# A change to a kernel

A Trainium2 kernel in Tile. Each change is traced through the code before it is run; then its result is given, and at the end why.

## The inputs

From the reference program:

~~~python
D_MODEL = 2048
BATCH = 1
SEQ = 256
DEPTH = 1
MEM_LEN = 256
D_MIX = D_MODEL
POOL_WIDTH = D_MIX // 4
POOL_WINDOWS = (2, 4, 8, 16)
POOL_GROUPS = len(POOL_WINDOWS)
POOL_GROUP_DIM = POOL_WIDTH // POOL_GROUPS
MLA_V_DIM = 128
MLA_HEADS = (D_MIX // 2) // MLA_V_DIM
MLA_NOPE_DIM = 128
MLA_ROPE_DIM = 64
MLA_QK_DIM = MLA_NOPE_DIM + MLA_ROPE_DIM
Q_LORA_RANK = 512
KV_LORA_RANK = 256
X_HEADS = 4
X_WIDTH = D_MIX // 4
X_HEAD_DIM = X_WIDTH // X_HEADS
D_FF = 5632
CONV_WIDTH = 3
ROPE_THETA = 10000.0
NORM_EPS = 1e-6
Q_BLOCK = 128
IN_COLS = POOL_WIDTH + Q_LORA_RANK + KV_LORA_RANK + MLA_ROPE_DIM + X_WIDTH
IN_SPLITS = (
    POOL_WIDTH,
    POOL_WIDTH + Q_LORA_RANK,
    POOL_WIDTH + Q_LORA_RANK + KV_LORA_RANK,
    POOL_WIDTH + Q_LORA_RANK + KV_LORA_RANK + MLA_ROPE_DIM,
)
kernel_name = "hybrid_pool_mla_memxattn_convglu"
_drawn_inputs = setup_inputs
def setup_inputs(seed: int = 0) -> dict:
    key = jax.random.key(seed)
    ks = jax.random.split(key, 24)
    f32 = jnp.float32
    L = DEPTH
    def nrm(k, shape, scale):
        return jax.random.normal(k, shape, f32) * scale
    def gain(k, n):
        return 1.0 + 0.02 * jax.random.normal(k, (L, n), f32)
    return {
        "x": nrm(ks[0], (BATCH, SEQ, D_MODEL), 1.0),
        "mem": nrm(ks[1], (BATCH, MEM_LEN, D_MODEL), 1.0),
        "g_mix": gain(ks[2], D_MODEL),
        "w_in": nrm(ks[3], (L, D_MODEL, IN_COLS), D_MODEL ** -0.5),
        "g_q_lat": gain(ks[4], Q_LORA_RANK),
        "w_q_up": nrm(ks[5], (L, Q_LORA_RANK, MLA_HEADS * MLA_QK_DIM), Q_LORA_RANK ** -0.5),
        "g_kv_lat": gain(ks[6], KV_LORA_RANK),
        "w_kv_up": nrm(ks[7], (L, KV_LORA_RANK, MLA_HEADS * (MLA_NOPE_DIM + MLA_V_DIM)), KV_LORA_RANK ** -0.5),
        "g_q_mla": gain(ks[8], MLA_QK_DIM),
        "g_k_mla": gain(ks[9], MLA_QK_DIM),
        "w_pool": nrm(ks[10], (L, POOL_GROUPS, POOL_GROUP_DIM, POOL_GROUP_DIM), POOL_GROUP_DIM ** -0.5),
        "pool_scale": 1.0 + 0.1 * jax.random.normal(ks[11], (L, POOL_WIDTH), f32),
        "g_mem": gain(ks[12], D_MODEL),
        "w_mem_kv": nrm(ks[13], (L, D_MODEL, 2 * X_WIDTH), D_MODEL ** -0.5),
        "g_q_x": gain(ks[14], X_HEAD_DIM),
        "g_k_x": gain(ks[15], X_HEAD_DIM),
        "w_o": nrm(ks[16], (L, D_MIX, D_MODEL), D_MIX ** -0.5),
        "g_ffn": gain(ks[17], D_MODEL),
        "w_gate": nrm(ks[18], (L, D_MODEL, D_FF), D_MODEL ** -0.5),
        "w_up": nrm(ks[19], (L, D_MODEL, D_FF), D_MODEL ** -0.5),
        "conv_w": nrm(ks[20], (L, CONV_WIDTH, D_FF), CONV_WIDTH ** -0.5),
        "conv_b": nrm(ks[21], (L, D_FF), 0.01),
        "w_down": nrm(ks[22], (L, D_FF, D_MODEL), D_FF ** -0.5),
    }
def setup_inputs(seed=0):
    import zlib
    import numpy as np
    out = dict(_drawn_inputs(seed))
    spreads = {}
    factors = {'g_mix': 5.477,
     'g_q_lat': 8.0,
     'g_kv_lat': 8.0,
     'g_q_mla': 8.0,
     'g_k_mla': 8.0,
     'g_mem': 8.0,
     'g_q_x': 8.0,
     'g_k_x': 8.0,
     'g_ffn': 4.067,
     'conv_b': 26.708}
    for name, (base, spread) in spreads.items():
        noise = np.random.default_rng([zlib.crc32(name.encode()), seed]).standard_normal(out[name].shape)
        drawn = base * np.exp(spread * noise) if base else spread * noise
        out[name] = __import__('jax').numpy.asarray(drawn.astype(out[name].dtype))
    for name, factor in factors.items():
        out[name] = (out[name] * factor).astype(out[name].dtype)
    return out
~~~

## The kernel

This version passes the check below. Parts that the changes do not touch are left out, as marked.

~~~python
import math
from contextlib import ExitStack
import numpy as np
import concourse.bass as bass
import concourse.tile as tile
from concourse import mybir
from concourse._compat import with_exitstack
from concourse.masks import make_causal_mask, make_identity
F32 = mybir.dt.float32
F32R = mybir.dt.float32r
BF16 = mybir.dt.bfloat16
AF = mybir.ActivationFunctionType
ALU = mybir.AluOpType
AX = mybir.AxisListType
P = 128
T = 256
NT = 2
D = 2048
KD = D // P
H = 8
NOPE = 128
ROPE = 64
QK = NOPE + ROPE
QR = 512
KVR = 256
XH = 4
XD = 128
DFF = 5632
KF = DFF // P
M = 256
EPS = 1e-6
WINDOWS = (2, 4, 8, 16)
STG = 2048
HS = 1024
NN = 512
PAIRS = KF // 2
KIND = "pSSSsSSSSSsSSSSSSSSSpp"
ORDER = (0, 1, 15, 2, 3, 16, 4, 5, 21, 17, 6, 7, 18, 8, 9, 19, 10, 11, 20, 12, 13, 14)
AWAY = (15, 16, 17, 18, 19, 20)
SEVEN = tuple(j for j, k in zip(ORDER, KIND) if k != "p")
SUMMED = tuple((c, j) for c in range(2) for j, k in zip(ORDER, KIND) if k == "S")
VEC = [
    ("g_mix", KD), ("g_ffn", KD), ("g_q_lat", QR // P), ("g_kv_lat", KVR // P),
    ("gq_nope", 1), ("gk_nope", 1), ("g_q_x", 1), ("g_k_x", 1), ("pool_scale", 4),
    ("cw0", KF), ("cw1", KF), ("cw2", KF), ("conv_b", KF),
]
VOFF = {}
_o = 0
for _n, _w in VEC:
    VOFF[_n] = _o
    _o += _w
NVEC = _o
TAB = {"cos": (0, NT * 32), "sin": (64, NT * 32), "gq": (128, 64), "gk": (192, 64), "edge": (256, 64)}
NTAB = 320
@with_exitstack
def layer(ctx, tc, xT_d, xn_d, memT_d, vec_d, tab_d, w_z_d, w_mqkr_d, w_q_d, w_kv_d, w_mem_d, w_pool_d, w_o_d,
          w_g_d, w_u_d, w_dn_d, out_d):
    nc = tc.nc
    const = ctx.enter_context(tc.tile_pool(name="const", bufs=1))
    stage = ctx.enter_context(tc.tile_pool(name="stage", bufs=1))
    psm = ctx.enter_context(tc.tile_pool(name="psm", bufs=4, space=bass.MemoryType.PSUM))
    psa = ctx.enter_context(tc.tile_pool(name="psa", bufs=4, space=bass.MemoryType.PSUM))
    uid = [0]
    def nm(s):
        uid[0] += 1
        return f"{s}_{uid[0]}"
    def ps_main():
        return psm.tile([P, 512], F32, tag="m", name=nm("psm"))
    def ps_aux():
        return psa.tile([P, 512], F32, tag="a", name=nm("psa"))
    def load_w(src, n, cut=STG, kept=False):
        raw = stage.tile([P, STG], F32, tag="wr", name=nm("wr"), bufs=3)
        for c in range(0, n, cut):
            keep(nc.sync.dma_start(raw[:, c:min(n, c + cut)], src[:, c:min(n, c + cut)]), kept)
        return raw[:]
    def keep(ins, on=True):
        return tc.keep_in_program_order(ins) if on else ins
    def split_w(raw, o, n, cut=HS, kept=False, shift=0):
        hi = stage.tile([P, HS + 64], F32R, tag="wh", name=nm("wh"), bufs=4)[:, shift:shift + HS]
        lo = stage.tile([P, HS + 64], F32R, tag="wl", name=nm("wl"), bufs=4)[:, shift:shift + HS]
        for c in range(0, n, cut):
            e = min(n, c + cut)
            keep(nc.scalar.copy(hi[:, c:e], raw[:, o + c:o + e]), kept)
            keep(nc.vector.tensor_tensor(lo[:, c:e], raw[:, o + c:o + e], hi[:, c:e].bitcast(F32), op=ALU.subtract),
                 kept)
        return hi, lo
    def two(act, k):
        if callable(act):
            return act(k)[:, 0], act(k)[:, 1]
        return act[:, k, 0:T], act[:, k, T:2 * T]
    def rounds(act, k, low):
        m = act(k)
        h, l = (m[:, 0], m[:, 1]) if len(m.shape) == 3 else (m[:, 0:T], m[:, T:2 * T])
        return (h,) if low else (h, l)
    def gemm_t(ps, raw, o, act, ks, first=True, last=True, between=None):
        ks = list(ks)
        nk = HS // P
        cs = range(0, len(ks), nk)
        for c in cs:
            kc = ks[c:c + nk]
            parts = split_w(raw, o + c * P, len(kc) * P, shift=16 if c // nk % 2 else 48)
            lows = (False, True) if c // nk % 2 == 0 else (True, False)
            for low in lows:
                for i, k in enumerate(kc):
                    for a, m in enumerate(rounds(act, k, low)):
                        nc.tensor.matmul(ps, parts[low][:, i * P:(i + 1) * P], m,
                                         start=first and c + i + a == 0 and not low,
                                         stop=last and c == cs[-1] and i == len(kc) - 1 and low == lows[1],
                                         skip_group_check=True)
            if between is not None and c == 0:
                between()
    def gemm_z(ps, raw, act, between, low_first):
        nk = HS // P
        parts = [split_w(raw, c * HS, HS, shift=16 if c else 48) for c in range(KD // nk)]
        for low in ((True, False) if low_first else (False, True)):
            for k in range(KD):
                i = k % nk
                for a, m in enumerate(rounds(act, k, low)):
                    keep(nc.tensor.matmul(ps, parts[k // nk][low][:, i * P:(i + 1) * P], m,
                                          start=k + a == 0 and low == low_first,
                                          stop=k == KD - 1 and low != low_first, skip_group_check=True))
            if low == low_first:
                between()
    def gemm_pair(pss, raws, act, between=None):
        nk = HS // P
        for s, (ps, raw) in enumerate(zip(pss, raws)):
# ... lines 127 to 129 left out
            for low in ((False, True) if s == 0 else (True, False)):
                for k in range(KD):
                    i = k % nk
                    for a, m in enumerate(rounds(act, k, low)):
                        nc.tensor.matmul(ps, parts[k // nk][low][:, i * P:(i + 1) * P], m,
                                         start=k + a == 0 and low == (s == 1), stop=k == KD - 1 and low == (s == 0),
                                         skip_group_check=True)
    def gemm_n(pss, hi, lo, act, k0, first, last, kept=False, by_span=False):
        nk, n = hi.shape[1], hi.shape[2]
        nj = len(pss[0])
# ... lines 140 to 143 left out
        for i in range(nk):
            for tt, j in order:
# ... lines 146 to 149 left out
                keep(nc.tensor.matmul(ps, xh, lo[:, i, o], start=False, stop=last and i == nk - 1), kept)
    def split_act(dst, src, scale=None, kept=False):
        h, l = (dst[:, 0], dst[:, 1]) if len(dst.shape) == 3 else (dst[:, 0:T], dst[:, T:2 * T])
        if scale is None:
            nc.scalar.copy(h, src)
            nc.vector.tensor_tensor(l, src, h.bitcast(F32), op=ALU.subtract)
        else:
            keep(nc.scalar.activation(h, src, AF.Copy, scale=scale), kept)
            keep(nc.vector.scalar_tensor_tensor(l, src, scale, h.bitcast(F32), op0=ALU.mult, op1=ALU.subtract), kept)
    vec = const.tile([P, NVEC + KD], F32, name="vec")[:, :NVEC]
    def v(name, i=0):
        o = VOFF[name] + i
        return vec[:, o:o + 1]
    eps = const.tile([P, 1], F32, name="eps")
    nc.vector.memset(eps[:], EPS)
    def rsqrt_(dst, src, scale):
        nc.scalar.activation(dst, src, AF.Sqrt, bias=eps[:], scale=scale)
        nc.vector.reciprocal(dst, dst)
    big = ctx.enter_context(tc.tile_pool(name="big", bufs=1))
    mix = ExitStack()
    mp = mix.enter_context(tc.tile_pool(name="mix", bufs=1))
    identf = mp.tile([P, P], F32, name="identf")
    identb = mp.tile([P, P], BF16, name="identb")
    cmask = mp.tile([P, P], BF16, name="cmask")
    ones = mp.tile([P, P], F32, name="ones")
    nc.vector.memset(ones[:], 1.0)
    x0 = mp.tile([P, 64 + KD * T], F32, tag="x", name="x0")
    xT = x0[:, 64:].rearrange("p (k t) -> p k t", t=T)
    small = mp.tile([P, 192], F32, name="small")
    so = [0]
    def sm(n):
        o = so[0]
        so[0] += n
        return small[:, o:o + n]
    def tok():
        return mp.tile([P, 512], F32, tag="tok", name=nm("tok"), bufs=3)
    def s4():
        return mp.tile([P, 4, T], F32, tag="s4", name=nm("s4"), bufs=2)
    class SumSq:
        def __init__(self):
            self.acc = mp.tile([P, 2, T], F32, tag="ssacc", name=nm("ssacc"), bufs=1)
            self.first = True
        def add(self, ch):
            sq = s4()
            keep(nc.scalar.activation(sq[:], ch, AF.Square))
            if self.first:
                keep(nc.vector.tensor_tensor(self.acc[:], sq[:, 0:2, :], sq[:, 2:4, :], op=ALU.add))
            else:
                for h in (0, 2):
                    keep(nc.vector.tensor_tensor(self.acc[:], self.acc[:], sq[:, h:h + 2, :], op=ALU.add))
            self.first = False
        def done(self):
            nc.vector.tensor_tensor(self.acc[:, 0, :], self.acc[:, 0, :], self.acc[:, 1, :], op=ALU.add)
            return self.acc[:, 0, :]
    def col_sums(ps, src):
        for tt in range(NT):
            nc.tensor.matmul(ps[:, tt:tt + 1], src[:, tt * P:(tt + 1) * P], ones[:, 0:1], start=True, stop=True)
    def head_sq(dst, src):
        sq = mp.tile([P, 512], F32, tag="hsq", name=nm("hsq"), bufs=2)
        s3 = sq[:, :src.shape[1] * src.shape[2]].rearrange("p (h d) -> p h d", h=src.shape[1])
        nc.scalar.activation(s3, src, AF.Square)
        nc.vector.tensor_reduce(dst, s3, axis=AX.X, op=ALU.add)
    def to_features(dst, src, tt, n, scale=None, eng=None, bank=ps_aux):
        ps = bank()
        for i in range(n):
            nc.tensor.transpose(ps[:, i * P:(i + 1) * P], src[:, i * P:(i + 1) * P], identf[:])
        d = dst[:, :, tt * P:(tt + 1) * P]
        p3 = ps[:, :n * P].rearrange("p (i t) -> p i t", t=P)
        if scale is not None:
            nc.scalar.activation(d, p3, AF.Copy, scale=scale)
        elif eng == "v":
            nc.vector.tensor_copy(d, p3)
        else:
            nc.scalar.copy(d, p3)
    KB = 12
    mgs = [big.tile([P, 2, n, T], F32R, tag=t, name="mg") for n, t in ((KB, "act"), (KD - KB, "act2"))]
    def mg(k):
        return mgs[k // KB][:, :, k % KB, :]
    xgs = [mp.tile([P, n, 2 * T], F32R, tag=t, name="xg") for n, t in ((KB, "cat"), (KD - KB, "xgt"))]
    def xg(k):
        return xgs[k // KB][:, k % KB, :]
    def xg2(k):
        return xg(k).rearrange("p (a t) -> p a t", a=2)
    raw0 = stage.tile([P, STG], F32, tag="wr", name=nm("wr"), bufs=3)[:]
# ... lines 234 to 241 left out
    warm = const.tile([P, 1], F32, name="warm")
    nc.scalar.activation(warm[:], eps[:], AF.Sqrt)
    ps = ps_aux()
    for _ in range(10):
        nc.tensor.matmul(ps[:, 0:P], ones[:], ones[:], start=True, stop=True)
    def mem_parts(a, b):
        for j in range(a, b):
            o = 64 - KD + j
            split_act(mg(j), xT[:, j, :], x0[:, o:o + 1], True)
    mv = mp.tile([P, NT, XH, XD], F32, name="mv")
    mqT = mp.tile([P, XH, T], F32, name="mqT")
    mkT = mp.tile([P, XH, M], F32, name="mkT")
    fmk, rm = sm(NT * XH), sm(2)
    ms = SumSq()
    def x_parts(a, b):
        for j in range(a, b):
            split_act(xg(j), xT[:, j, :], v("g_mix", j), True)
# ... lines 259 to 263 left out
        raw = raw0 if c == 0 else load_w(w_mem_d[c], STG, HS if c == 1 else STG)
# ... lines 265 to 280 left out
    ps = ps_aux()
    col_sums(ps, ms.done())
    rsqrt_(rm, ps[:, 0:2], 1.0 / D)
    def mem_key(tt):
        t = tok()
        t3 = t[:].rearrange("p (h d) -> p h d", d=XD)
        f = fmk[:, tt * XH:(tt + 1) * XH]
        nc.scalar.activation(t[:], pss_m[tt][0], AF.Copy, scale=rm[:, tt:tt + 1])
        head_sq(f, t3)
        rsqrt_(f, f, 1.0 / XD)
        nc.vector.tensor_tensor(t3, t3, f.unsqueeze(2).to_broadcast([P, XH, XD]), op=ALU.mult)
        to_features(mkT, t, tt, XH, None, "v", ps_main)
    def mem_val(tt):
        nc.scalar.activation(mv[:, tt], pss_m[tt][1].rearrange("p (h d) -> p h d", d=XD), AF.Copy,
                             scale=rm[:, tt:tt + 1])
    pss_m = pss
    tab = mp.tile([P, NTAB], F32, name="tab")
# ... lines 298 to 301 left out
    rot = mp.tile([P, 2, NT, 4, 32], F32, name="rot")
# ... lines 303 to 313 left out
    def x_load():
        i = len(x_pieces)
        sq = s4()[:].rearrange("p a t -> p (a t)")
        nc.gpsimd.dma_start(sq, xn_d[i // 2][:, (i % 2) * HS:(i % 2 + 1) * HS])
        x_pieces.append(sq)
    def x_square(i):
        sq = x_pieces[i]
        keep(nc.scalar.activation(sq, sq, AF.Square, accum_out=ssq_x[:, i:i + 1]))
    def x_rstd():
        keep(nc.vector.tensor_reduce(rx, ssq_x.rearrange("p (t h) -> p t h", h=2), axis=AX.X, op=ALU.add))
        rsqrt_(rx, rx, 1.0 / D)
        nc.vector.tensor_tensor(rx2, rx, rx, op=ALU.mult)
    NH = 288
    kr = mp.tile([P, NT, ROPE], F32, name="kr")
# ... lines 328 to 331 left out
        raw = load_w(w_mqkr_d[c], 2 * 576)
# ... lines 333 to 346 left out
    rxb = mp.tile([P, T], F32, name="rxb")
    def mq_done():
        x_rstd()
        for tt in range(NT):
            t = tok()
            nc.scalar.copy(t[:, 0:NH], pss[tt][0][:, :NH])
            nc.scalar.copy(t[:, NH:512], pss[tt][1][:, :512 - NH])
            nc.scalar.copy(kr[:, tt, :], pss[tt][1][:, 512 - NH:NH])
            head_sq(fmq3[:, tt], t[:].rearrange("p (h d) -> p h d", d=XD))
            nc.vector.tensor_scalar(fmq3[:, tt], fmq3[:, tt], rx2[:, tt:tt + 1], None, op0=ALU.mult)
# ... lines 357 to 362 left out
        for tt in range(NT):
            nc.vector.tensor_scalar(dx[:, tt * P:(tt + 1) * P], identf[:], rx[:, tt:tt + 1], None, op0=ALU.mult)
        ps = ps_aux()
        nc.tensor.matmul(ps[:, 0:T], ones[:], dx[:, 0:T], start=True, stop=True)
        nc.scalar.copy(rxb[:], ps[:, 0:T])
    class Head:
        def __init__(self, scores, spans, f, v_of, dst):
            self.scores, self.spans, self.f, self.v_of, self.dst = scores, spans, f, v_of, dst
            self.blocks = [(k, i) for k in range(2) for i, (a, b) in enumerate(spans) if b - a > k * P]
        def score(self):
            ps = ps_aux()
            self.scores(ps)
            p = self.p = mp.tile([P, 512], F32, tag="p", name=nm("p"), bufs=2)
            st = mp.tile([P, 8], F32, tag="st", name=nm("st"), bufs=4)
            n = len(self.spans)
            for i, (a, b) in enumerate(self.spans):
                nc.vector.tensor_reduce(st[:, i:i + 1], ps[:, a:b], axis=AX.X, op=ALU.max, negate=True)
            nc.vector.tensor_tensor(st[:, 2:2 + n], st[:, 0:n], self.f, op=ALU.mult)
            for i, (a, b) in enumerate(self.spans):
# ... lines 382 to 386 left out
        def turn(self):
            tp = ps_aux()
            for x, (k, i) in enumerate(self.blocks):
                a = self.spans[i][0]
                keep(nc.tensor.transpose(tp[:, x * P:(x + 1) * P], self.p[:, a + k * P:a + (k + 1) * P], identf[:]))
            self.pT = mp.tile([P, 512], F32, tag="pT", name=nm("pT"), bufs=2)
            nb = len(self.blocks) * P
            nc.scalar.copy(self.pT[:, :nb], tp[:, :nb])
        def values(self):
            nb = len(self.blocks) * P
            o = ps_aux()
            keep(nc.tensor.matmul(o[:, 0:T], self.v_of(0), self.pT[:, 0:T], start=True, stop=False,
                                  skip_group_check=True))
            keep(nc.tensor.matmul(o[:, 2 * T - nb:T] if nb < 2 * T else o[:, 0:T], self.v_of(1), self.pT[:, T:nb],
                                  start=False, stop=True, skip_group_check=True))
            split_act(self.dst, o[:, 0:T])
    def mem_head(h):
        def scores(ps):
            for tt in range(NT):
                keep(nc.tensor.matmul(ps[:, tt * M:(tt + 1) * M], mqT[:, h, tt * P:(tt + 1) * P], mkT[:, h, :],
                                      start=True, stop=True))
        return Head(scores, ((0, M), (M, 2 * M)), fmq3[:, :, h], lambda k: mv[:, k, h, :], catm[:, h, :])
    catm = mp.tile([P, XH, 2 * T], F32R, name="catm")
    mem_heads = [mem_head(h) for h in range(XH)]
    beside = {1: ((0, 0), (1, 0)), 2: ((0, 1),), 3: ((0, 2), (2, 0), (1, 1)), 4: ((1, 2), (3, 0), (2, 1)),
              5: ((2, 2), (3, 1)), 6: ((3, 2),)}
    def mem_steps(m):
        if m == 0:
            mq_done()
        for h, step in beside.get(m, ()):
            (mem_heads[h].score, mem_heads[h].turn, mem_heads[h].values)[step]()
        if m == 6:
            latent_scales()
    dp = ctx.enter_context(tc.tile_pool(name="dram", bufs=1, space=bass.MemoryType.DRAM))
    tsum = dp.tile([P, len(SUMMED), STG], F32, name="tsum")
    def job_place():
        return fp.tile([P, STG], F32, tag="wj", name=nm("wj"), bufs=2)[:]
    def job_load(i, raw):
        keep(nc.gpsimd.dma_start(raw, w_dn_d[SUMMED[i]]))
        return i, raw
    def job_sums(i, raw):
        r = raw.rearrange("p (b n) -> p b n", n=NN)
        for d, a, b in ((1, 0, 1), (0, 2, 0), (2, 2, 1), (3, 3, 2)):
            keep(nc.vector.tensor_tensor(r[:, d], r[:, a], r[:, b], op=ALU.subtract))
        for h in range(2):
            keep(nc.gpsimd.dma_start(tsum[:, i, h * HS:(h + 1) * HS], raw[:, h * HS:(h + 1) * HS]))
    MID = 4
    wa = big.tile([P, 3, STG], F32, tag="act", name="wa")
    wb = big.tile([P, STG], F32, tag="act2", name="wb")
    mid = []
    def mid_jobs(m):
        if m in (2, 3):
            for i in (2 * m - 4, 2 * m - 3):
                mid.append(job_load(i, wa[:, i, :] if i < 3 else wb[:]))
        if m > 2:
            job_sums(*mid.pop(0))
    zl = mp.tile([P, 6, 2 * T], F32R, tag="zl", name="zl")
    zs = mp.tile([P, 2, T], F32, name="zs")
    x1n = mp.tile([P, 64 + NT * D], F32, tag="x", name="x1n")[:, 64:].rearrange("p (t d) -> p t d", d=D)
    for m in range(6):
        raw = load_w(w_z_d[m], STG)
        if m in (1, 3):
            keep(nc.sync.dma_start(x1n[:, m // 2, :], xn_d[m // 2]))
        ps = ps_main()[:, 0:T]
        gemm_z(ps, raw, xg, lambda: mem_steps(m), m % 2 == 1)
        a = zs[:, m // 4, :]
        if m % 4 == 0:
            nc.scalar.activation(a, ps, AF.Square)
        else:
            t = mp.tile([P, T], F32, tag="zsq", name=nm("zsq"), bufs=2)
            nc.scalar.activation(t[:], ps, AF.Square)
            nc.vector.tensor_tensor(a, a, t[:], op=ALU.add)
        split_act(zl[:, m, :], ps, v("g_q_lat", m) if m < 4 else v("g_kv_lat", m - 4))
        mid_jobs(m)
    sl, sl2 = sm(4), sm(4)
    def latent_scales():
        ps = ps_aux()
        for i in range(2):
            col_sums(ps[:, 2 * i:2 * i + 2], zs[:, i, :])
        for i in range(2):
            o = slice(2 * i, 2 * i + 2)
            nc.vector.tensor_tensor(sl[:, o], ps[:, o], rx2, op=ALU.mult)
            rsqrt_(sl[:, o], sl[:, o], 1.0 / (QR if i == 0 else KVR))
            nc.vector.tensor_tensor(sl[:, o], sl[:, o], rx, op=ALU.mult)
        nc.vector.tensor_tensor(sl2, sl, sl, op=ALU.mult)
    sq_, skv, sq2, skv2 = sl[:, 0:2], sl[:, 2:4], sl2[:, 0:2], sl2[:, 2:4]
    zp = mp.tile([P, 4, T], F32, name="zp")
    wp = mp.tile([P, 4 * P], F32, name="wp")
    def pool_in(g):
        raw = load_w(w_z_d[6 + g], STG)
        ps = ps_main()[:, 0:T]
        gemm_z(ps, raw, xg, lambda: mem_steps(6 + g), False) if g == 0 else gemm_t(ps, raw, 0, xg, range(KD))
        nc.vector.tensor_tensor(zp[:, g, :], ps, rxb[:], op=ALU.mult)
    def pool_mix():
        nc.scalar.dma_start(wp[:], w_pool_d)
        cur, w = zp, 1
        for g in range(4):
            nxt = s4()
            nc.vector.tensor_copy(nxt[:, g:4, 0:w], cur[:, g:4, 0:w])
            nc.vector.tensor_tensor(nxt[:, g:4, w:T], cur[:, g:4, w:T], cur[:, g:4, 0:T - w], op=ALU.add)
            cur = nxt
            w *= 2
            s = cur[:, g, :]
            e = TAB["edge"][0] + 16 * g
            nc.vector.tensor_tensor(s[:, 0:16], s[:, 0:16], tab[:, e:e + 16], op=ALU.mult)
            nc.vector.scalar_tensor_tensor(zp[:, g, :], s, 1.0 / w, zp[:, g, :], op0=ALU.mult, op1=ALU.subtract)
    def pool_out():
        for a in range(2):
            ps = ps_aux()
            for g in (2 * a, 2 * a + 1):
                keep(nc.tensor.matmul(ps[:, (g % 2) * T:(g % 2 + 1) * T], wp[:, g * P:(g + 1) * P], zp[:, g, :],
                                      start=True, stop=True))
            for g in (2 * a, 2 * a + 1):
                split_act(cat[:, g, :], ps[:, (g % 2) * T:(g % 2 + 1) * T], v("pool_scale", g))
    qkv = big.tile([P, 24, T], F32, tag="act", name="qkv")
    qnT, knT, krT, qrT = qkv[:, 0:8], qkv[:, 8:16], qkv[:, 16:24], mqT
    nc.gpsimd.memset(krT, 0.0)
    vv = big.tile([P, 8, T], F32, tag="act2", name="vv")[:].rearrange("p a t -> p (a t)").rearrange("p (t h d) -> p t h d", t=NT, h=H)
    ssq = sm(2 * NT * H)
    ssq_n = ssq[:, 0:16].rearrange("p (t h) -> p t h", h=H)
    ssq_r = ssq[:, 16:32].rearrange("p (t h) -> p t h", h=H)
    def rotate(dst, src, s, tt, nh):
        x1, x2 = src[:, :, 0:32], src[:, :, 32:64]
        r = [rot[:, s, tt, i, :].unsqueeze(1).to_broadcast([P, nh, 32]) for i in range(4)]
        tt_ = mp.tile([P, 512], F32, tag="hsq", name=nm("rt"), bufs=2)
        t = tt_[:, :nh * 64].rearrange("p (a h d) -> p a h d", a=2, h=nh)
        for a, b, (ra, rb), op, o in ((x1, x2, (r[0], r[1]), ALU.subtract, 0), (x2, x1, (r[2], r[3]), ALU.add, 32)):
            nc.vector.tensor_tensor(t[:, 0], a, ra, op=ALU.mult)
            nc.vector.tensor_tensor(t[:, 1], b, rb, op=ALU.mult)
            nc.vector.tensor_tensor(dst[:, :, o:o + 32], t[:, 0], t[:, 1], op=op)
    def q_up(n):
        raw = load_w(w_q_d[n], STG)
        pss = [[ps_main()[:]] for _ in range(NT)]
        for i in range(2):
            hi, lo = split_w(raw, i * HS, HS)
            gemm_n(pss, hi.rearrange("p (k n) -> p k n", n=512), lo.rearrange("p (k n) -> p k n", n=512),
                   zl, 2 * i, i == 0, i == 1)
        for tt in range(NT):
            ps = pss[tt][0]
            t = tok()
            if n < 2:
                nc.scalar.copy(t[:], ps)
                head_sq(ssq_n[:, tt, 4 * n:4 * n + 4], t[:].rearrange("p (h d) -> p h d", d=NOPE))
                to_features(qnT[:, 4 * n:4 * n + 4], t, tt, 4, gqk[:, 0:1])
            else:
                t1 = tok()
                nc.scalar.copy(t1[:], ps)
                p3 = t1[:].rearrange("p (h d) -> p h d", d=ROPE)
                head_sq(ssq_r[:, tt, :], p3)
                rotate(t[:].rearrange("p (h d) -> p h d", d=ROPE), p3, 0, tt, H)
                to_features(qrT, t, tt, 4)
    sskr, fk, fkn, fkr = sm(NT), sm(NT * H), sm(NT * H), sm(NT * H)
    krr = mp.tile([P, NT, 1, ROPE], F32, name="krr")
# ... lines 540 to 543 left out
    def kv_up(n):
        raw = load_w(w_kv_d[n], STG)
        for h in range(2):
            pss = [[ps_main()[:]] for _ in range(NT)]
            hi, lo = split_w(raw, h * HS, HS)
            gemm_n(pss, hi.rearrange("p (k n) -> p k n", n=512), lo.rearrange("p (k n) -> p k n", n=512),
                   zl, 4, True, True)
            for tt in range(NT):
                ps = pss[tt][0]
                p3 = ps.rearrange("p (h d) -> p h d", d=128)
                if n == 1:
                    nc.scalar.activation(vv[:, tt, 4 * h:4 * h + 4, :], p3, AF.Copy, scale=skv[:, tt:tt + 1])
                    continue
                t = tok()
                t3 = t[:].rearrange("p (h d) -> p h d", d=NOPE)
                o = slice(tt * H + 4 * h, tt * H + 4 * h + 4)
                nc.scalar.copy(t[:], ps)
                head_sq(fk[:, o], t3)
                nc.vector.tensor_scalar(fk[:, o], fk[:, o], skv2[:, tt:tt + 1], sskr[:, tt:tt + 1],
                                        op0=ALU.mult, op1=ALU.add)
                rsqrt_(fk[:, o], fk[:, o], 1.0 / QK)
                nc.vector.tensor_scalar(fkn[:, o], fk[:, o], skv[:, tt:tt + 1], None, op0=ALU.mult)
                nc.vector.tensor_scalar(fkr[:, o], fk[:, o], rx[:, tt:tt + 1], None, op0=ALU.mult)
                nc.vector.tensor_tensor(t3, t3, fkn[:, o].unsqueeze(2).to_broadcast([P, 4, NOPE]), op=ALU.mult)
                to_features(knT[:, 4 * h:4 * h + 4], t, tt, 4, None, "v")
    pool_in(0)
    mid_jobs(6)
    q_up(2)
    pool_in(1)
    kv_up(0)
    pool_in(2)
    q_up(0)
    pool_in(3)
    cat = mp.tile([P, KB, 2 * T], F32R, tag="cat", name="cat")
    pool_mix()
    q_up(1)
    fq = sm(NT * H)
    fq3 = fq.rearrange("p (t h) -> p t h", h=H)
    nc.vector.tensor_tensor(fq, ssq[:, 0:16], ssq[:, 16:32], op=ALU.add)
    for tt in range(NT):
        nc.vector.tensor_scalar(fq3[:, tt], fq3[:, tt], sq2[:, tt:tt + 1], None, op0=ALU.mult)
    rsqrt_(fq, fq, 1.0 / QK)
    for tt in range(NT):
        nc.vector.tensor_scalar(fq3[:, tt], fq3[:, tt], sq_[:, tt:tt + 1], 1.0 / math.sqrt(QK),
                                op0=ALU.mult, op1=ALU.mult)
    kv_up(1)
    def rope_keys():
        for tt in range(NT):
            t = tok()
            nc.vector.tensor_tensor(t[:].rearrange("p (h d) -> p h d", d=ROPE), krr[:, tt].to_broadcast([P, H, ROPE]),
                                    fkr[:, tt * H:(tt + 1) * H].unsqueeze(2).to_broadcast([P, H, ROPE]), op=ALU.mult)
            ps = ps_aux()
            for i in range(4):
                nc.tensor.transpose(ps[:, i * P:(i + 1) * P], t[:, i * P:(i + 1) * P], identf[:])
            p3 = ps[:].rearrange("p (i t) -> p i t", t=P)
            k4 = krT.rearrange("p (i e) t -> p i e t", e=2)
            for e in range(2):
                r = slice(e * ROPE, (e + 1) * ROPE)
                nc.vector.tensor_copy(k4[r, :, e, tt * P:(tt + 1) * P], p3[r])
    def mla_head(h):
        def scores(ps):
            for tt, (a, n) in enumerate(((0, P), (P, 2 * P))):
                q = slice(tt * P, (tt + 1) * P)
                for l, r, o, b, e in ((qnT[:, h, q], knT[:, h, 0:n], a, True, False),
                                      (qrT[:, h // 2, q], krT[:, h, 0:n], a, False, False),
                                      (identb[:], cmask[:], a + n - P, False, True)):
                    keep(nc.tensor.matmul(ps[:, o:a + n], l, r, start=b, stop=e, skip_group_check=True))
        return Head(scores, ((0, P), (P, 3 * P)), fq3[:, :, h], lambda k: vv[:, k, h, :], cat[:, 4 + h, :])
    mla_heads = [mla_head(h) for h in range(H)]
# ... lines 613 to 631 left out
    FIRST = (1, 3, 4, 6, 7, 9, 10, 12)
    def first_load(i):
        return job_load(MID + i, mp.tile([P, STG], F32, tag=("xgt", "zl")[i % 2], name=nm("wk"))[:])
    waiting = [first_load(i) for i in range(2)]
    parts = [0]
    def first_jobs():
        if parts[0] in FIRST:
            i, raw = waiting.pop(0)
            job_sums(i, raw)
            if i + 2 < MID + len(FIRST):
                waiting.append(first_load(i + 2 - MID))
        parts[0] += 1
    def out_part(i, n, pss, c, o):
        raw = load_w(w_o_d[i, n, c], STG)
        for h in range(2):
            hi, lo = split_w(raw, h * HS, HS)
            w = [t.rearrange("p (k n) -> p k n", n=NN) for t in (hi, lo)]
            k = c * 4 + h * 2
            act, k = (cat, 4 + k) if i else (cat, k) if k < 4 else (catm, k - 4)
# ... lines 651 to 656 left out
    def out_add(n, pss):
        for tt in range(NT):
            x = x1n[:, tt, n * NN:(n + 1) * NN]
            nc.vector.tensor_tensor(x, x, pss[tt][0], op=ALU.add)
    pss = {}
    for n, c in ((0, 1), (1, 1), (0, 0), (1, 0), (2, 0), (2, 1), (3, 0), (3, 1)):
        begun = n in pss
        if not begun:
            pss[n] = [[ps_main()[:]] for _ in range(NT)]
        out_part(0, n, pss[n], c, int(begun))
        if begun:
            out_add(n, pss[n])
    x1s = dp.tile([P, NT, D], F32, name="x1s")
    h2s = [big.tile([P, 2, n, T], F32R, tag=t, name="h2") for n, t in ((KB, "act"), (KD - KB, "act2"))]
    def h2(k):
        return h2s[k // KB][:, :, k % KB, :]
    ssx = const.tile([P, NT, 4], F32, name="ssx")
    def out_done(n, pss):
        out_add(n, pss)
        for tt in range(NT):
            x = x1n[:, tt, n * NN:(n + 1) * NN]
            sq = tok()
            nc.scalar.activation(sq[:], x, AF.Square, accum_out=ssx[:, tt, n:n + 1])
            nc.gpsimd.dma_start(x1s[:, tt, n * NN:(n + 1) * NN], x)
    def turn(n):
        for m in range(4 * n, 4 * n + 4):
            ps = ps_aux()
            for tt in range(NT):
                nc.tensor.transpose(ps[:, tt * P:(tt + 1) * P], x1n[:, tt, m * P:(m + 1) * P], identf[:])
            split_act(h2(m), ps[:, 0:T], v("g_ffn", m))
# ... lines 687 to 689 left out
            out_part(1, n, pss, c, c)
        out_done(n, pss)
        if n:
            turn(n - 1)
    rc = const.tile([P, NT], F32, name="rc")
    r1 = const.tile([P, T], F32, name="r1")
    def x1_rstd():
        nc.vector.tensor_reduce(rc[:], ssx[:], axis=AX.X, op=ALU.add)
        rsqrt_(rc[:], rc[:], 1.0 / D)
        dg = tok()
        for tt in range(NT):
            nc.vector.tensor_scalar(dg[:, tt * P:(tt + 1) * P], identf[:], rc[:, tt:tt + 1], None, op0=ALU.mult)
        ps = ps_aux()
        nc.tensor.matmul(ps[:, 0:T], ones[:], dg[:, 0:T], start=True, stop=True)
        nc.scalar.copy(r1[:], ps[:, 0:T])
    aT = {}
    hold = {}
    def glu(f, psg, psu, home=None):
        g = fp.tile([P, T], F32, tag="g", name=nm("g"), bufs=1)
        keep(nc.vector.tensor_tensor(g[:], psg, r1[:], op=ALU.mult))
        gc = fp.tile([P, T], F32, tag="gc", name=nm("gc"), bufs=1)
        nc.scalar.activation(gc[:], g[:], AF.Identity, bias=v("conv_b", f), scale=v("cw2", f))
        for d, w in ((1, "cw1"), (2, "cw0")):
            nc.vector.scalar_tensor_tensor(gc[:, d:T], g[:, 0:T - d], v(w, f), gc[:, d:T], op0=ALU.mult, op1=ALU.add)
        nc.scalar.activation(gc[:], gc[:], AF.Silu)
        j, e = f // 2, f % 2
        if j not in SEVEN:
            if e == 0:
                aT[j] = fp.tile([P, 2, 2 * T], F32R, name=nm("aT"))
            nc.vector.tensor_tensor(gc[:], psu, gc[:], op=ALU.mult)
            split_act(aT[j][:, e, :], gc[:])
            return
        if e == 0:
            aT[j] = (home if j == PAIRS - 1 else away() if j in AWAY
                     else fp.tile([P, 14, P], F32R, name=nm("aS"))[:])
            hold[j] = fp.tile([P, 8, P], F32, tag="s8", name=nm("s8"), bufs=1)
        elif home is not None:
            aT[j] = home
        s = hold[j]
        o = 0 if e else 6
        nc.vector.tensor_tensor(s[:, o:o + 2, :].rearrange("p a t -> p (a t)"), psu, gc[:], op=ALU.mult)
        if e:
            for d, a, op, b in ((2, 7, ALU.add, 1), (3, 2, ALU.subtract, 6), (4, 6, ALU.subtract, 7),
                                (5, 0, ALU.subtract, 3)):
                nc.vector.tensor_tensor(s[:, d, :], s[:, a, :], s[:, b, :], op=op)
            hi, lo = (aT[j][:, i:i + 7].rearrange("p a t -> p (a t)") for i in (0, 7))
            sf = s[:, 0:7, :].rearrange("p a t -> p (a t)")
            nc.scalar.copy(hi, sf)
            nc.vector.tensor_tensor(lo, sf, hi.bitcast(F32), op=ALU.subtract)
            if j in AWAY:
                nc.gpsimd.dma_start(forms[:, AWAY.index(j)], aT[j])
    forms = dp.tile([P, len(AWAY), 14, P], F32R, name="forms")
    def away():
        return fp.tile([P, 14, P], F32R, tag="aL", name=nm("aL"), bufs=1)[:]
    raws = [load_w(w[0], STG) for w in (w_g_d, w_u_d)]
    pss = [ps_main()[:, 0:T] for _ in range(2)]
    for ps, raw in zip(pss, raws):
        gemm_t(ps, raw, 0, h2, range(8), last=False)
    turn(3)
    for i, (ps, raw) in enumerate(zip(pss, raws)):
        gemm_t(ps, raw, HS, h2, range(8, KD), first=False)
        if i == 0:
            x1_rstd()
    mix.close()
    fp = ctx.enter_context(tc.tile_pool(name="ffn", bufs=1))
    begun = MID + len(FIRST)
    job = job_load(begun, job_place())
    late = len(SUMMED) - begun
    job_at = {1 + i * (KF - 7) // (late - 1): begun + i for i in range(late)}
    for f in range(1, KF):
        rows = [load_w(w[f], STG, kept=True) for w in (w_g_d, w_u_d)]
        behind = (lambda p=pss: glu(0, *p)) if f == 1 else None
        pss = [ps_main()[:, 0:T] for _ in range(2)]
# ... lines 763 to 765 left out
        if f in job_at:
            now, n = job, job_at[f] + 1
            job = job_load(n, job_place()) if n < len(SUMMED) else None
            job_sums(*now)
    dn = big.tile([P, 12, NN], F32, tag="act", name="dn")
    aS = big.tile([P, 14, P], F32R, tag="act2", name="aS")
    glu(KF - 1, *pss, aS[:])
    cnt = [0]
    def load_dn(src, a=0):
        cnt[0] += 1
        n = cnt[0] % 6
        raw = (dn[:, 4:8].rearrange("p b n -> p (b n)") if n == 0 else job_place() if n % 3 == 1
               else stage.tile([P, STG], F32, tag="wr", name=nm("wr"), bufs=3)[:])
        nc.sync.dma_start(raw[:, a:STG], src[:, a:STG])
        return raw
    def prod(ps, a, b, first, last):
        nc.tensor.matmul(ps, a[0], b[0], start=first, stop=False)
        nc.tensor.matmul(ps, a[1], b[0], start=False, stop=False)
        nc.tensor.matmul(ps, a[0], b[1], start=False, stop=last)
    def plain(c, j, own, first, last, kept, between=None, by_bank=False):
        raw = load_dn(w_dn_d[c, j])
        ws = [split_w(raw, 0, HS, kept=kept)]
        if between is not None:
            between()
        ws.append(split_w(raw, HS, HS, kept=kept))
        order = [(k, t, n) for k in range(2) for t in range(NT) for n in range(2)]
        if by_bank:
            order.sort(key=lambda o: o[1:])
        for k, t, n in order:
            a = [aT[j][:, k, o + t * P:o + (t + 1) * P] for o in (0, T)]
            s = 1 - n
            prod(own[t, n], a, [w[:, s * NN:(s + 1) * NN] for w in ws[k]], first and k == 0, last and k == 1)
    def fetch(j):
        aT[j] = away()
        nc.gpsimd.dma_start(aT[j], forms[:, AWAY.index(j)])
    ready = {}
    def make_sums(c, j):
        raw = load_dn(w_dn_d[c, j])
        r = raw.rearrange("p (b n) -> p b n", n=NN)
        for d, a, b in ((1, r[:, 0], r[:, 1]), (0, r[:, 2], r[:, 0]), (2, r[:, 2], dn[:, 1]), (3, r[:, 3], dn[:, 2])):
            keep(nc.vector.tensor_tensor(dn[:, d], a, b, op=ALU.subtract))
        ready[c, j] = (raw, dn[:, 0:4].rearrange("p b n -> p (b n)"))
    def seven(c, j, own, com, first, last, kept, between):
        if (c, j) in SUMMED:
            raw = load_dn(w_dn_d[c, j], NN)
            sums = load_dn(tsum[:, SUMMED.index((c, j))])
        else:
            raw, sums = ready.pop((c, j))
        b11 = split_w(raw, NN, NN, kept=kept)
        b2 = split_w(raw, 2 * NN, HS, kept=kept)
        if between is not None:
            between()
        t31 = split_w(sums, 0, HS, kept=kept)
        t24 = split_w(sums, HS, HS, kept=kept)
        for (b, s), f, ps, own_ in (((b11, 0), 6, com[0], False), ((b2, 0), 5, own[0, 1], True),
                                    ((b2, 1), 0, own[0, 0], True), ((t31, 1), 2, com[1], False),
                                    ((t31, 0), 4, com[3], False), ((t24, 0), 3, com[2], False),
                                    ((t24, 1), 1, own[1, 0], True)):
            prod(ps, [aT[j][:, i + f, :] for i in (0, 7)], [w[:, s * NN:(s + 1) * NN] for w in b],
                 first and not own_, last and not own_)
    def common(c, com, step):
        v1, u2, u3, u5 = (dn[:, i, :] for i in range(4))
        if step == 0:
            for t in range(NT):
                for n in range(2):
                    o = c * HS + n * NN
                    nc.sync.dma_start(dn[:, 8 + 2 * t + n, :], x1s[:, t, o:o + NN])
        elif step == 1:
            keep(nc.scalar.copy(v1, com[0]))
            for u, a, b in ((u2, v1, com[2]), (u3, u2, com[3]), (u5, u3, com[1]), (u2, u2, com[1])):
                keep(nc.vector.tensor_tensor(u, a, b, op=ALU.add))
        else:
            for i, u in enumerate((v1, u2, u3, u5)):
                t = i // 2
                keep(nc.vector.scalar_tensor_tensor(dn[:, 8 + i, :], u, rc[:, t:t + 1], dn[:, 8 + i, :],
                                                    op0=ALU.mult, op1=ALU.add))
    def finish(c, own, eng):
        for t in range(NT):
            for n in range(2):
                o = dn[:, 8 + 2 * t + n, :]
                keep(nc.vector.scalar_tensor_tensor(o, own[t, n], rc[:, t:t + 1], o, op0=ALU.mult, op1=ALU.add))
                eng.dma_start(out_d[t][:, c * HS + n * NN:c * HS + (n + 1) * NN], o)
    done = None
    for c in range(2):
        own_ps, com_ps = (ps_main, ps_aux) if c else (ps_aux, ps_main)
        own = {(t, n): own_ps()[:] for t in range(NT) for n in range(2)}
        com = None
        rest = [j for j in ORDER if j in AWAY]
        fetch(rest.pop(0))
        for i, j in enumerate(ORDER):
            kept = c > 0 or i > 1
            between = None
            if i == 0 and done is not None:
                between = lambda o=done: finish(0, o, nc.gpsimd)
            elif i >= PAIRS - 2:
                between = lambda s=i - PAIRS + 3: common(c, com, s)
            elif KIND[i + 1] == "s":
                between = lambda j=ORDER[i + 1]: make_sums(c, j)
            if j in SEVEN:
                if com is None:
                    com = [com_ps()[:] for _ in range(4)]
                seven(c, j, own, com, j == SEVEN[0], j == SEVEN[-1], kept, between)
                if j in AWAY and rest:
                    fetch(rest.pop(0))
            else:
                plain(c, j, own, i == 0, i == PAIRS - 1, kept, between, i == PAIRS - 1)
            if i == PAIRS - 6:
                common(c, None, 0)
        done = own
    finish(1, done, nc.sync)
def _pack(**i):
    a = {n: np.asarray(x) for n, x in i.items()}
    f32 = np.float32
    def cols(w):
        k, m = w.shape[0] // P, w.shape[1] // P
        return np.ascontiguousarray(w.reshape(k, P, m, P).transpose(2, 1, 0, 3)).reshape(m, P, k * P)
    def rows(w, nk):
        k, n = w.shape[0] // P, w.shape[1]
        return np.ascontiguousarray(w.reshape(k // nk, nk, P, n).transpose(0, 2, 1, 3)).reshape(k // nk, P, nk * n)
    def feat(x):
        return np.ascontiguousarray(x.T.reshape(-1, P, x.shape[0]).transpose(1, 0, 2))
    def per_part(x):
        return x.reshape(-1, P).T
# ... lines 889 to 903 left out
    tok = lambda t: t.reshape(NT, P, half).transpose(1, 0, 2).reshape(P, NT * half)
# ... lines 905 to 932 left out
def kernel(**inputs):
# ... lines 934 to 938 left out
    for name, x in _pack(**inputs).items():
        arrays[f"in_{name}"] = x
        args.append(nc.dram_tensor(f"in_{name}", x.shape, F32, kind="ExternalInput").ap())
    args.append(nc.dram_tensor("out_t", (NT, P, D), F32, kind="ExternalOutput").ap())
# ... lines 943 to 947 left out
~~~

## The check

Each version is built for the chip and then run in the instruction-level simulator with its race detector on. The run must end, and the outputs must be finite and agree with the reference within bounds. A version can fail by a data race, a semaphore race, a deadlock, NaN or inf, wrong values, a read of memory that it has not written, or a refusal by the build. The simulator fills memory that was never written with NaN and refuses most reads of bytes that still belong to an earlier tile. Tile gives a tile its slot at its first write; tiles of one tag take their slots in the order in which the code first writes them, while other ready work may be reordered; a deadlock over slots is found when the kernel is built.

## Change 1, to the kernel above

~~~diff
--- before.py
+++ after.py
@@ -34,10 +34,11 @@
 HS = 1024
 NN = 512
 PAIRS = KF // 2
-KIND = "pSSSsSSSSSsSSSSSSSSSpp"
-ORDER = (0, 1, 15, 2, 3, 16, 4, 5, 21, 17, 6, 7, 18, 8, 9, 19, 10, 11, 20, 12, 13, 14)
-AWAY = (15, 16, 17, 18, 19, 20)
+KIND = "pSSSsSSSSSsSSSSsSSSSpp"
+ORDER = (0, 1, 16, 2, 3, 4, 17, 5, 21, 6, 18, 7, 8, 9, 19, 10, 11, 12, 20, 13, 14, 15)
+AWAY = (16, 17, 18, 19, 20)
 SEVEN = tuple(j for j, k in zip(ORDER, KIND) if k != "p")
+FORM = (5, 0, 6, 1, 2, 3, 4)
 SUMMED = tuple((c, j) for c in range(2) for j, k in zip(ORDER, KIND) if k == "S")
 VEC = [
     ("g_mix", KD), ("g_ffn", KD), ("g_q_lat", QR // P), ("g_kv_lat", KVR // P),
@@ -421,8 +422,8 @@
     tsum = dp.tile([P, len(SUMMED), STG], F32, name="tsum")
     def job_place():
         return fp.tile([P, STG], F32, tag="wj", name=nm("wj"), bufs=2)[:]
-    def job_load(i, raw):
-        keep(nc.gpsimd.dma_start(raw, w_dn_d[SUMMED[i]]))
+    def job_load(i, raw, eng=nc.gpsimd):
+        keep(eng.dma_start(raw, w_dn_d[SUMMED[i]]))
         return i, raw
     def job_sums(i, raw):
         r = raw.rearrange("p (b n) -> p b n", n=NN)
@@ -430,16 +431,15 @@
             keep(nc.vector.tensor_tensor(r[:, d], r[:, a], r[:, b], op=ALU.subtract))
         for h in range(2):
             keep(nc.gpsimd.dma_start(tsum[:, i, h * HS:(h + 1) * HS], raw[:, h * HS:(h + 1) * HS]))
-    MID = 4
     wa = big.tile([P, 3, STG], F32, tag="act", name="wa")
-    wb = big.tile([P, STG], F32, tag="act2", name="wb")
+    mid_places = [wa[:, i, :] for i in range(2)]
+    MID = len(mid_places)
     mid = []
     def mid_jobs(m):
-        if m in (2, 3):
-            for i in (2 * m - 4, 2 * m - 3):
-                mid.append(job_load(i, wa[:, i, :] if i < 3 else wb[:]))
-        if m > 2:
-            job_sums(*mid.pop(0))
+        for i in {5: (0,), 6: (1,)}.get(m, ()):
+            job_sums(*mid[i])
+        for i in {4: (0,), 5: (1,)}.get(m, ()):
+            mid.append(job_load(i, mid_places[i], nc.sync))
     zl = mp.tile([P, 6, 2 * T], F32R, tag="zl", name="zl")
     zs = mp.tile([P, 2, T], F32, name="zs")
     x1n = mp.tile([P, 64 + NT * D], F32, tag="x", name="x1n")[:, 64:].rearrange("p (t d) -> p t d", d=D)
@@ -500,7 +500,6 @@
                 split_act(cat[:, g, :], ps[:, (g % 2) * T:(g % 2 + 1) * T], v("pool_scale", g))
     qkv = big.tile([P, 24, T], F32, tag="act", name="qkv")
     qnT, knT, krT, qrT = qkv[:, 0:8], qkv[:, 8:16], qkv[:, 16:24], mqT
-    nc.gpsimd.memset(krT, 0.0)
     vv = big.tile([P, 8, T], F32, tag="act2", name="vv")[:].rearrange("p a t -> p (a t)").rearrange("p (t h d) -> p t h d", t=NT, h=H)
     ssq = sm(2 * NT * H)
     ssq_n = ssq[:, 0:16].rearrange("p (t h) -> p t h", h=H)
@@ -569,6 +568,8 @@
     pool_in(0)
     mid_jobs(6)
     q_up(2)
+    mid_jobs(7)
+    nc.gpsimd.memset(krT, 0.0)
     pool_in(1)
     kv_up(0)
     pool_in(2)
@@ -705,7 +706,8 @@
     aT = {}
     hold = {}
     def glu(f, psg, psu, home=None):
-        g = fp.tile([P, T], F32, tag="g", name=nm("g"), bufs=1)
+        bank = ps_aux()
+        g = bank[:, 0:T]
         keep(nc.vector.tensor_tensor(g[:], psg, r1[:], op=ALU.mult))
         gc = fp.tile([P, T], F32, tag="gc", name=nm("gc"), bufs=1)
         nc.scalar.activation(gc[:], g[:], AF.Identity, bias=v("conv_b", f), scale=v("cw2", f))
@@ -722,20 +724,25 @@
         if e == 0:
             aT[j] = (home if j == PAIRS - 1 else away() if j in AWAY
                      else fp.tile([P, 14, P], F32R, name=nm("aS"))[:])
-            hold[j] = fp.tile([P, 8, P], F32, tag="s8", name=nm("s8"), bufs=1)
+            hold[j] = fp.tile([P, 5, P], F32, tag="s5", name=nm("s5"), bufs=1), bank[:, T:T + P]
         elif home is not None:
             aT[j] = home
-        s = hold[j]
-        o = 0 if e else 6
-        nc.vector.tensor_tensor(s[:, o:o + 2, :].rearrange("p a t -> p (a t)"), psu, gc[:], op=ALU.mult)
-        if e:
-            for d, a, op, b in ((2, 7, ALU.add, 1), (3, 2, ALU.subtract, 6), (4, 6, ALU.subtract, 7),
-                                (5, 0, ALU.subtract, 3)):
-                nc.vector.tensor_tensor(s[:, d, :], s[:, a, :], s[:, b, :], op=op)
-            hi, lo = (aT[j][:, i:i + 7].rearrange("p a t -> p (a t)") for i in (0, 7))
-            sf = s[:, 0:7, :].rearrange("p a t -> p (a t)")
-            nc.scalar.copy(hi, sf)
-            nc.vector.tensor_tensor(lo, sf, hi.bitcast(F32), op=ALU.subtract)
+        s, a21 = hold[j]
+        a12, s3, s4, s5, a22 = (s[:, i, :] for i in range(5))
+        if not e:
+            nc.vector.tensor_tensor(a22, psu[:, 0:P], gc[:, 0:P], op=ALU.mult)
+            nc.vector.tensor_tensor(a21, psu[:, P:T], gc[:, P:T], op=ALU.mult)
+        else:
+            a11, s2 = bank[:, T:T + P], bank[:, T + P:2 * T]
+            for d, o in ((a11, 0), (a12, P)):
+                nc.vector.tensor_tensor(d, psu[:, o:o + P], gc[:, o:o + P], op=ALU.mult)
+            for d, a, op, b in ((s2, a21, ALU.add, a12), (s3, s2, ALU.subtract, a22), (s4, a22, ALU.subtract, a21),
+                                (s5, a11, ALU.subtract, s3)):
+                nc.vector.tensor_tensor(d, a, b, op=op)
+            for src, i, n in ((s[:].rearrange("p a t -> p (a t)"), 0, 5), (bank[:, T:2 * T], 5, 2)):
+                hi, lo = (aT[j][:, o + i:o + i + n].rearrange("p a t -> p (a t)") for o in (0, 7))
+                nc.scalar.copy(hi, src)
+                nc.vector.tensor_tensor(lo, src, hi.bitcast(F32), op=ALU.subtract)
             if j in AWAY:
                 nc.gpsimd.dma_start(forms[:, AWAY.index(j)], aT[j])
     forms = dp.tile([P, len(AWAY), 14, P], F32R, name="forms")
@@ -817,10 +824,10 @@
             between()
         t31 = split_w(sums, 0, HS, kept=kept)
         t24 = split_w(sums, HS, HS, kept=kept)
-        for (b, s), f, ps, own_ in (((b11, 0), 6, com[0], False), ((b2, 0), 5, own[0, 1], True),
-                                    ((b2, 1), 0, own[0, 0], True), ((t31, 1), 2, com[1], False),
-                                    ((t31, 0), 4, com[3], False), ((t24, 0), 3, com[2], False),
-                                    ((t24, 1), 1, own[1, 0], True)):
+        for (b, s), f, ps, own_ in (((b11, 0), FORM[6], com[0], False), ((b2, 0), FORM[5], own[0, 1], True),
+                                    ((b2, 1), FORM[0], own[0, 0], True), ((t31, 1), FORM[2], com[1], False),
+                                    ((t31, 0), FORM[4], com[3], False), ((t24, 0), FORM[3], com[2], False),
+                                    ((t24, 1), FORM[1], own[1, 0], True)):
             prod(ps, [aT[j][:, i + f, :] for i in (0, 7)], [w[:, s * NN:(s + 1) * NN] for w in b],
                  first and not own_, last and not own_)
     def common(c, com, step):
~~~

### Trace

1. The hunks, in order.
- `KIND`, `ORDER`, `AWAY`: a third "s" at index 15, `AWAY` shrinks to five pairs, and `SUMMED` goes from 34 to 32 entries. `FORM` is new.
- `job_load` takes an engine.
- `MID` goes from 4 to 2, `wb` (tag "act2") is removed, and `mid_jobs` loads on `nc.sync` at m = 4, 5 and sums at m = 5, 6.
- The `krT` memset (tag "act") moves behind `q_up(2)`, and `mid_jobs(7)` is added.
- `glu`: `g` moves into a `ps_aux()` bank (tag "a", 4 slots).
- `glu`: `s8` becomes `s5` in SBUF. `a21`, `a11` and `s2` live in PSUM banks, and `aT[j]` is filled in two pieces.
- `seven` indexes `aT` through `FORM`.

2. Are the tables consistent? `KIND` has 22 letters: p at 0, 20, 21 and s at 4, 10, 15, so 16 "S". `ORDER` holds each of 0 to 21 once. The plain pairs are 0, 14, 15 and the "s" pairs are 3, 18, 10. The `AWAY` pairs sit at indices 2, 6, 8... correcting by count: 16 at 2, 17 at 6, 18 at 10, 19 at 14, 20 at 18. `fetch` follows that order, each after the previous one's `seven`. `make_sums` runs in `between` at i = 3, 9, 14, and `ready.pop` takes it at i + 1. It writes `dn[:, 0:4]`, which `common` first reuses at i = 20, after the last of those reads. The tables hold together.

3. Is every `tsum` entry written? Mid jobs cover 0 and 1, the first jobs 2 to 9, and `begun` = 10. `late` = 32 − 10 = 22, the same as the earlier 34 − 12, so `job_at` has keys `1 + i*37//21`: 1, 2, 4, ..., 38, all distinct, with values 10 to 31. In `mid_jobs`, m = 4 loads `mid[0]`, m = 5 sums `mid[0]` and then loads `mid[1]`, m = 6 sums `mid[1]`, and m = 7 does nothing. No list index is used early. `wa[:, 2]` is neither written nor read. A plain fp32 load from `nc.sync` needs no cast and is legal.

4. Does the moved memset precede its readers, and is the "act" slot free? `qkv` takes the slot at its first write. `q_up(2)` writes `qrT`, which is `mqT`, so the memset is still the first write of `qkv`. It follows `job_sums(1)`, the last reader of `wa`. `knT` is written in `kv_up(0)`, after it. `rope_keys` is called from left-out lines (`mla_steps`), which stand after `kv_up(1)`. The load into `wa` at m = 4 waits on readers of `mgs[0]`, which are traced earlier. No cycle arises here.

5. Do the forms match? The old order of `s` was 0 = a11, 1 = a12, 2 = s2, 3 = s3, 4 = s4, 5 = s5, 6 = a22, 7 = a21. The new `aT` order is 0 = a12, 1 = s3, 2 = s4, 3 = s5, 4 = a22, then `bank[:, T:2*T]` gives 5 = a11 and 6 = s2. The old-to-new map is 0→5, 1→0, 2→6, 3→1, 4→2, 5→3, 6→4, which is exactly `FORM = (5, 0, 6, 1, 2, 3, 4)`. The formulas agree too: s2 = a21 + a12, s3 = s2 − a22, s4 = a22 − a21, s5 = a11 − s3. Shapes: five forms are 640 columns, two are 256, and `bank[:, 256:512]` is 256.

6. Who writes the new bytes before they are read? At e = 0, `a22` and `a21` (columns 256 to 384 of the even bank) are written. At e = 1, `a11` and `a12` are written first, then s2, s3, s4, s5 in an order where each input exists. All five rows of `s` and both halves of `bank[:, T:2*T]` are written before the copies. For plain pairs only `bank[:, 0:T]` is used.

7. Are the operands legal? The Trainium skill, page "PSUM — Partial Sum Buffer", states that a VectorE instruction may take at most one tensor input from PSUM, and that such writes need a 4-byte dtype. All writes are fp32. The inputs, one instruction at a time:
- `g = psg * r1`: one PSUM input, PSUM output.
- `scalar_tensor_tensor(gc, g, v, gc)`: `g` only.
- `a22`, `a21`, `a11`, `a12`: `psu` only, since `gc` is SBUF.
- `s2`: `a21` in PSUM, `a12` in SBUF.
- `s3`: `s2` in PSUM, `a22` in SBUF.
- `s4`: `a21` only. `s5`: `a11` only.
- `lo`: `src` in PSUM at most, `hi` in SBUF.

No instruction has two PSUM inputs. No GpSimd instruction or DMA touches a bank, since the `forms` DMA reads `aT[j]` in SBUF.

8. Can two engines meet in one bank? The same page states that two engines on one bank and quadrant collide even at disjoint columns. In the even bank ScalarE reads `g` while VectorE reads `g` and later writes `a21`. The write of `a21` needs `gc` after Silu, which follows ScalarE's read through the chain on `gc`. The ScalarE read of `g` and the VectorE reads of `g` are chained by `gc` as well. In the odd bank `nc.scalar.copy(hi, src)` reads `a11` and `s2`. The VectorE read of `a11` for `s5` comes earlier: the first ScalarE copy waits for `s5`, and the second is held behind that read because Tile serializes two engines on one bank of a tile. The last `lo` waits on `hi`. Tile also serializes two engines on one bank of a tile.

9. Do the PSUM slots suffice? The even bank lives until `s4` of the next `glu`, so two of four "a" slots are live at once. f = 2, 3 take two banks, f = 4 takes another, and so on to f = 43. In the tail, `own` for c = 0 takes four "a" tiles. Their first writes are matmuls, and two of them wait for the banks of f = 42 and 43. Those are released by `glu(43)`, which needs `psu`, the `s5` slot and `aS`. `aS` needs only the release of `h2s[1]`. None of these waits on a down matmul. The first matmul on each `own` tile has `start` set (`first and k == 0`), so leftover data from `glu` is overwritten. The calls of `glu` in lines 763 to 765 and part of `gemm_pair` are left out.

10. Does the "ffn" pool fit? Growth: pair 15 is now resident as `aT` [2, 512] fp32r, +4096 bytes per partition. Pair 14 was plain before and stays so. Pair 13 was plain and is now in `SEVEN`, going from 4096 to 14·128·4 = 7168, +3072. Shrinkage: `g` −1024, and `s8` to `s5` from 4096 to 2560, −1536. The net is +4608.
The new "ffn" sum: `aS` for pairs 1 to 13 is 13·7168 = 93184, three plain tiles 12288, `aL` 7168, `s5` 2560, `gc` 1024, `wj` 16384, total 132608.
"stage" is 3·8192 + 8·4352 = 59392. "big" is 24576 + 8192 = 32768. "const" is about 0.94 KiB for `vec`, 1024 for `r1` and some small tiles, near 2200.
The total is about 226,970 bytes. The passing version therefore holds about 222,360, already above the 208 KiB (212,992) that the Trainium skill, page "SBUF — State Buffer", gives as usable beside the full descriptor scratch. The bound in force is set in left-out lines of `kernel` or by the builder. The physical size is 229,376, which leaves about 2,400 bytes.

11. Correction to step 10: the plain-tile and sums tiles carry unique names, so each holds its own slot, and the count stands. One point weakens it. `name=nm("aS")` has no tag, and if the default tag were shared, the sums above would overstate both versions. The printed lines need all these tiles live until the down phase, so they are distinct. The new total is under the physical size, and the reserve cannot be read from the printed lines.

12. Weighing. Indices, forms, operand rules, bank ordering and slots all close. The riskiest new access is the read of `a21` from the previous call's bank, closed by its write at e = 0 under the same tile held in `hold[j]`. The open item is space: +4608 bytes with about 2.4 KB left under the physical size. A refusal would need a reserve between about 2.4 and 7 KB, which no printed line shows. The forecast is a pass, with a build refusal for space as the main alternative.

Verdict before the run: it passes the check (chance of passing: 66 in 100).

### Result

The version passed the check.

## Why change 1 passed

A near version deadlocked:

~~~text
DeadlockException: Deadlock detected!
Tile qkv_1377 (needed by I-1378, InstMemset from kernel.py::503) is waiting for a slot of tag 'act' of pool 'big' (bufs=1); all of that tag's slots are held by wa_844.
Tile psa_248_1828 (needed by I-1829, InstMatmult from kernel.py::216) is waiting for a slot of tag 'a' of pool 'psa' (bufs=4); all of that tag's slots are held by psa_219_1652, psa_222_1669, psa_229_1704, psa_232_1721.
Tile tok_272_1974 (needed by I-1975, InstTensorCopy from kernel.py::528) is waiting for a slot of tag 'tok' of pool 'mix' (bufs=3); all of that tag's slots are held by tok_246_1823, tok_249_1834, tok_269_1963.
[cut]
~~~

From that version to this one:

~~~diff
--- before.py
+++ after.py
@@ -501,5 +501,4 @@
     qkv = big.tile([P, 24, T], F32, tag="act", name="qkv")
     qnT, knT, krT, qrT = qkv[:, 0:8], qkv[:, 8:16], qkv[:, 16:24], mqT
-    nc.gpsimd.memset(krT, 0.0)
     vv = big.tile([P, 8, T], F32, tag="act2", name="vv")[:].rearrange("p a t -> p (a t)").rearrange("p (t h d) -> p t h d", t=NT, h=H)
     ssq = sm(2 * NT * H)
@@ -571,4 +570,5 @@
     q_up(2)
     mid_jobs(7)
+    nc.gpsimd.memset(krT, 0.0)
     pool_in(1)
     kv_up(0)
~~~

The most fragile place is the single slot of tag "act" in pool `big` (`bufs=1`), which `wa` and `qkv` share. The rule is in the check's text and in the message: a tile gets its slot at its first write and waits while all of that tag's slots are held, here while the earlier tile `wa` still has accesses outstanding.

The first write of `qkv` is `nc.gpsimd.memset(krT, 0.0)`, since `q_up(2)` writes `qrT`, which is `mqT`. The last reader of `wa` is `job_sums`, called from `mid_jobs(6)`: four VectorE subtractions and two `nc.gpsimd.dma_start(tsum[...], raw[...])` stores, on the memset's engine.

In the near version the memset stands before `pool_in(0)` and `mid_jobs(6)`. The message shows `qkv_1377`, needed by the memset I-1378, waiting for the slot held by `wa_844`. The message is cut, so the closing edge is inferred: likely the stores that release `wa` queue behind the waiting memset on GpSimd, and the "a" and "tok" waits follow from it. Placed after `mid_jobs(7)`, the memset follows every printed access to `wa`.

The starting kernel had the early memset too, but its jobs on `wa` (0 to 2) were summed at m = 3, 4, 5, before the memset, and `mid_jobs(6)` read only `wb`. The near version's `mid_jobs` is the same as this one's. A chip run: not run.

The trace in hindsight. Step 4 decided it: the memset is the first write of `qkv` and follows the last reader of `wa`. It missed why the move is needed: `mid_jobs(6)` now reads `wa`.

Step 10 holds. Its growth can be recounted from the tiles: before, plain 0, 13, 14 (12288) plus `aS` for 1 to 12 (86016); now 12288 plus 93184, +7168. That equals its 4096 + 3072, so +4608 stands. 

Steps 4, 9 and 10 rested on left-out lines (`mla_steps`, the `glu` calls, `kernel`). The build settles the space doubt of steps 10 to 12 and the PSUM slot question of step 9.

To carry over. When a change moves the last reader of a tile later in the program, find the first write of the next tile in the same `bufs=1` tag and check that it still stands after that reader, above all when both are issued from the same engine.
